# Memory-token transposes spread over two query projections, and an early drain of the first FFN gate tile

A Trainium2 kernel in raw Bass, reviewed for correctness before it was run.

## The reference

~~~python
import math, functools
import jax, jax.numpy as jnp
from jax import lax
import numpy as np
D_MODEL = 1024
BATCH = 1
SEQ = 1024
DEPTH = 1
DEC_BATCH = 8
DEC_SEQ = 1
PAST_LEN = 8192
PAGE_SIZE = 128
MLA_HEADS = 8
MLA_NOPE = 64
MLA_ROPE = 32
MLA_VDIM = 64
Q_LORA = 384
KV_LORA = 256
HG_HEADS = 4
HG_DK = 128
HG_DV = 128
HG_CHUNK = 32
MLA_WIDTH = MLA_HEADS * MLA_VDIM
HG_QK = HG_HEADS * HG_DK
HG_WIDTH = HG_HEADS * HG_DV
MIX_WIDTH = MLA_WIDTH + HG_WIDTH
OFF_CKV = Q_LORA
OFF_KR = OFF_CKV + KV_LORA
OFF_HG = OFF_KR + MLA_ROPE
IN_COLS = OFF_HG + 2 * HG_QK + 2 * HG_WIDTH
MEM_TOKENS = 256
MEM_HEADS = 4
MEM_HDIM = 128
D_FF = 2816
CONV_W = 3
Q_BLOCK = 128
ROPE_BASE = 10000.0
EPS = 1e-6
kernel_name = 'hybrid_mla_hgrn2_decode_step'
def rms_norm(x, g):
    xf = x.astype(jnp.float32)
    y = xf * lax.rsqrt(jnp.mean(xf * xf, axis=-1, keepdims=True) + EPS)
    return (y * g.astype(jnp.float32)).astype(x.dtype)
def rope(x, pos):
    half = x.shape[-1] // 2
    inv = ROPE_BASE ** (-jnp.arange(half, dtype=jnp.float32) / half)
    ang = pos[:, None] * inv[None, :]
    ang = ang.reshape(ang.shape[:1] + (1,) * (x.ndim - 3) + ang.shape[1:])
    cos, sin = jnp.cos(ang), jnp.sin(ang)
    xf = x.astype(jnp.float32)
    x1, x2 = xf[..., :half], xf[..., half:]
    return jnp.concatenate([x1 * cos - x2 * sin, x1 * sin + x2 * cos], axis=-1).astype(x.dtype)
def mla_prompt_attention(q_nope, q_rope, c_kv, k_rope, w_uk, w_uv):
    B, T = c_kv.shape[:2]
    k_nope = jnp.einsum('btl,lhn->bthn', c_kv, w_uk)
    v = jnp.einsum('btl,lhv->bthv', c_kv, w_uv)
    scale = (MLA_NOPE + MLA_ROPE) ** -0.5
    qb = math.gcd(T, Q_BLOCK)
    key_pos = jnp.arange(T)
    def block(i):
        s0 = i * qb
        qn = lax.dynamic_slice_in_dim(q_nope, s0, qb, axis=1)
        qr = lax.dynamic_slice_in_dim(q_rope, s0, qb, axis=1)
        s = (jnp.einsum('bqhn,bkhn->bhqk', qn, k_nope)
             + jnp.einsum('bqhr,bkr->bhqk', qr, k_rope)).astype(jnp.float32) * scale
        q_pos = s0 + jnp.arange(qb)
        s = jnp.where(key_pos[None, :] <= q_pos[:, None], s, -jnp.inf)
        p = jax.nn.softmax(s, axis=-1).astype(v.dtype)
        return jnp.einsum('bhqk,bkhv->bqhv', p, v)
    out = lax.map(block, jnp.arange(T // qb))
    return out.transpose(1, 0, 2, 3, 4).reshape(B, T, MLA_HEADS, MLA_VDIM)
def mla_sample_attention(q_nope, q_rope, c_kv, k_rope, ckv_past, krope_past, w_uk, w_uv):
    T = c_kv.shape[1]
    P = ckv_past.shape[1]
    scale = (MLA_NOPE + MLA_ROPE) ** -0.5
    q_lat = jnp.einsum('bthn,lhn->bthl', q_nope, w_uk)
    s_past = (jnp.einsum('bthl,bpl->bhtp', q_lat, ckv_past)
              + jnp.einsum('bthr,bpr->bhtp', q_rope, krope_past))
    s_new = (jnp.einsum('bthl,bsl->bhts', q_lat, c_kv)
             + jnp.einsum('bthr,bsr->bhts', q_rope, k_rope))
    causal = jnp.tril(jnp.ones((T, T), dtype=bool))
    s_new = jnp.where(causal, s_new.astype(jnp.float32), -jnp.inf)
    s = jnp.concatenate([s_past.astype(jnp.float32), s_new], axis=-1) * scale
    p = jax.nn.softmax(s, axis=-1).astype(c_kv.dtype)
    lat = (jnp.einsum('bhtp,bpl->bthl', p[..., :P], ckv_past)
           + jnp.einsum('bhts,bsl->bthl', p[..., P:], c_kv))
    return jnp.einsum('bthl,lhv->bthv', lat, w_uv)
def hgrn2_scan(q, k, v, log_f, s0):
    B, T, H, DK = q.shape
    DV = v.shape[-1]
    c = math.gcd(T, HG_CHUNK)
    n = T // c
    def to_chunks(a):
        return a.astype(jnp.float32).reshape(B, n, c, H, a.shape[-1]).transpose(1, 0, 3, 2, 4)
    qc, kc, vc, gc = to_chunks(q), to_chunks(k), to_chunks(v), to_chunks(log_f)
    mask = jnp.tril(jnp.ones((c, c), dtype=bool))
    def step(S, inp):
        qi, ki, vi, gi = inp
        b = jnp.cumsum(gi, axis=-2)
        q_t = qi * jnp.exp(b)
        a = jnp.einsum('bhtd,bhsd->bhts', q_t, ki * jnp.exp(-b))
        a = jnp.where(mask, a, 0.0)
        o = jnp.einsum('bhts,bhsv->bhtv', a, vi) + jnp.einsum('bhtd,bhdv->bhtv', q_t, S)
        decay = jnp.exp(b[..., -1, :])
        S = decay[..., None] * S + jnp.einsum('bhsd,bhsv->bhdv', ki * jnp.exp(b[..., -1:, :] - b), vi)
        return S, o
    S, o = lax.scan(step, s0.astype(jnp.float32), (qc, kc, vc, gc))
    o = o.transpose(1, 0, 3, 2, 4).reshape(B, T, H, DV)
    return o, S
def hgrn2_group(zh, lb, g_norm, s0):
    B, T, _ = zh.shape
    q = zh[..., :HG_QK].reshape(B, T, HG_HEADS, HG_DK)
    f_raw = zh[..., HG_QK:2 * HG_QK].astype(jnp.float32)
    i_in = zh[..., 2 * HG_QK:2 * HG_QK + HG_WIDTH].reshape(B, T, HG_HEADS, HG_DV)
    gate = zh[..., 2 * HG_QK + HG_WIDTH:]
    f = lb + (1.0 - lb) * jax.nn.sigmoid(f_raw)
    k = (1.0 - f).reshape(B, T, HG_HEADS, HG_DK)
    log_f = jnp.log(f).reshape(B, T, HG_HEADS, HG_DK)
    o, S = hgrn2_scan(q, k, i_in, log_f, s0)
    o = rms_norm(o, g_norm).reshape(B, T, HG_WIDTH) * jax.nn.silu(gate.astype(jnp.float32))
    return o.astype(zh.dtype), S
def memory_kv(mem, g_mem, w_mk, w_mv):
    m = rms_norm(mem, g_mem)
    k = jnp.einsum('bmd,dhe->bmhe', m, w_mk)
    v = jnp.einsum('bmd,dhe->bmhe', m, w_mv)
    return k, v
def memory_attention(h, mem_k, mem_v, w_mq, w_mo):
    q = jnp.einsum('btd,dhe->bthe', h, w_mq)
    s = jnp.einsum('bthe,bmhe->bhtm', q, mem_k).astype(jnp.float32) * (MEM_HDIM ** -0.5)
    p = jax.nn.softmax(s, axis=-1).astype(mem_v.dtype)
    o = jnp.einsum('bhtm,bmhe->bthe', p, mem_v)
    return jnp.einsum('bthe,hed->btd', o, w_mo)
def conv_ffn(h, prefix, w_up, conv_w, conv_b, w_down):
    T = h.shape[1]
    ab = jnp.einsum('btd,df->btf', h, w_up)
    a, gate_in = ab[..., :D_FF], ab[..., D_FF:]
    ext = jnp.concatenate([prefix.astype(a.dtype), a], axis=1)
    conv = conv_b
    for tap in range(CONV_W):
        conv = conv + ext[:, tap:tap + T] * conv_w[tap]
    y = jnp.einsum('btf,fd->btd', jax.nn.silu(conv) * gate_in, w_down)
    return y, ext[:, T:]
def trunk_layer(x, start, mla_attend, s0, conv_prefix, mem_k, mem_v, p):
    B, T, _ = x.shape
    pos = jnp.arange(T, dtype=jnp.float32) + start
    h = rms_norm(x, p['norm_mix'])
    z = jnp.einsum('btd,dc->btc', h, p['w_in'])
    c_q = rms_norm(z[..., :OFF_CKV], p['norm_q'])
    c_kv = rms_norm(z[..., OFF_CKV:OFF_KR], p['norm_kv'])
    k_rope = rope(z[..., OFF_KR:OFF_HG], pos)
    q = jnp.einsum('btc,chd->bthd', c_q, p['w_uq'])
    q_nope, q_rope = q[..., :MLA_NOPE], rope(q[..., MLA_NOPE:], pos)
    o_mla = mla_attend(q_nope, q_rope, c_kv, k_rope).reshape(B, T, MLA_WIDTH)
    o_hg, s_new = hgrn2_group(z[..., OFF_HG:], p['lb'], p['norm_hg'], s0)
    x = x + jnp.einsum('btc,cd->btd', jnp.concatenate([o_mla, o_hg], axis=-1), p['w_out'])
    x = x + memory_attention(rms_norm(x, p['norm_memx']), mem_k, mem_v, p['w_mq'], p['w_mo'])
    y, conv_tail = conv_ffn(rms_norm(x, p['norm_ffn']), conv_prefix, p['w_up'], p['conv_w'], p['conv_b'], p['w_down'])
    x = x + y
    return x, c_kv, k_rope, s_new, conv_tail
def setup_inputs(seed: int = 0) -> dict:
    key = jax.random.key(seed)
    ks = iter(jax.random.split(key, 48))
    def nrm(shape, scale):
        return jax.random.normal(next(ks), shape, jnp.float32) * scale
    def gain(shape):
        return 1.0 + 0.01 * jax.random.normal(next(ks), shape, jnp.float32)
    n_pages = PAST_LEN // PAGE_SIZE
    n_used = DEC_BATCH * n_pages
    n_pool = n_used + max(1, n_used // 4)
    page_table = jax.random.permutation(next(ks), n_pool)[:n_used].reshape(DEC_BATCH, n_pages).astype(jnp.int32)
    return {
        'x_prompt': nrm((BATCH, SEQ, D_MODEL), 1.0),
        'x_sample': nrm((DEC_BATCH, DEC_SEQ, D_MODEL), 1.0),
        'mem_prompt': nrm((BATCH, MEM_TOKENS, D_MODEL), 1.0),
        'cache_ckv': nrm((DEPTH, n_pool, PAGE_SIZE, KV_LORA), 1.0),
        'cache_krope': nrm((DEPTH, n_pool, PAGE_SIZE, MLA_ROPE), 1.0),
        'page_table': page_table,
        'cache_mem_k': nrm((DEPTH, DEC_BATCH, MEM_TOKENS, MEM_HEADS, MEM_HDIM), 1.0),
        'cache_mem_v': nrm((DEPTH, DEC_BATCH, MEM_TOKENS, MEM_HEADS, MEM_HDIM), 1.0),
        'state_hgrn': nrm((DEPTH, DEC_BATCH, HG_HEADS, HG_DK, HG_DV), 0.5),
        'state_conv': nrm((DEPTH, DEC_BATCH, CONV_W - 1, D_FF), 1.0),
        'norm_mix': gain((DEPTH, D_MODEL)),
        'w_in': nrm((DEPTH, D_MODEL, IN_COLS), D_MODEL ** -0.5),
        'norm_q': gain((DEPTH, Q_LORA)),
        'norm_kv': gain((DEPTH, KV_LORA)),
        'w_uq': nrm((DEPTH, Q_LORA, MLA_HEADS, MLA_NOPE + MLA_ROPE), Q_LORA ** -0.5),
        'w_uk': nrm((DEPTH, KV_LORA, MLA_HEADS, MLA_NOPE), KV_LORA ** -0.5),
        'w_uv': nrm((DEPTH, KV_LORA, MLA_HEADS, MLA_VDIM), KV_LORA ** -0.5),
        'hg_lb_raw': nrm((DEPTH + 1, HG_QK), 0.1),
        'norm_hg': gain((DEPTH, HG_DV)),
        'w_out': nrm((DEPTH, MIX_WIDTH, D_MODEL), MIX_WIDTH ** -0.5),
        'norm_memx': gain((DEPTH, D_MODEL)),
        'norm_mem': gain((DEPTH, D_MODEL)),
        'w_mq': nrm((DEPTH, D_MODEL, MEM_HEADS, MEM_HDIM), D_MODEL ** -0.5),
        'w_mk': nrm((DEPTH, D_MODEL, MEM_HEADS, MEM_HDIM), D_MODEL ** -0.5),
        'w_mv': nrm((DEPTH, D_MODEL, MEM_HEADS, MEM_HDIM), D_MODEL ** -0.5),
        'w_mo': nrm((DEPTH, MEM_HEADS, MEM_HDIM, D_MODEL), (MEM_HEADS * MEM_HDIM) ** -0.5),
        'norm_ffn': gain((DEPTH, D_MODEL)),
        'w_up': nrm((DEPTH, D_MODEL, 2 * D_FF), D_MODEL ** -0.5),
        'conv_w': nrm((DEPTH, CONV_W, D_FF), CONV_W ** -0.5),
        'conv_b': nrm((DEPTH, D_FF), 0.01),
        'w_down': nrm((DEPTH, D_FF, D_MODEL), D_FF ** -0.5),
        'norm_final': gain((D_MODEL,)),
    }
def reference(x_prompt, x_sample, mem_prompt, cache_ckv, cache_krope, page_table, cache_mem_k, cache_mem_v,
              state_hgrn, state_conv, norm_mix, w_in, norm_q, norm_kv, w_uq, w_uk, w_uv, hg_lb_raw, norm_hg,
              w_out, norm_memx, norm_mem, w_mq, w_mk, w_mv, w_mo, norm_ffn, w_up, conv_w, conv_b, w_down,
              norm_final):
    lb_all = jnp.cumsum(jax.nn.softmax(hg_lb_raw.astype(jnp.float32), axis=0), axis=0)
    past_len = page_table.shape[1] * cache_ckv.shape[2]
    bp, db = x_prompt.shape[0], x_sample.shape[0]
    xp, xs = x_prompt, x_sample
    ckv_p_l, kr_p_l, mk_p_l, mv_p_l, s_p_l, cv_p_l = [], [], [], [], [], []
    ckv_s_l, kr_s_l, s_s_l, cv_s_l = [], [], [], []
    for l in range(DEPTH):
        p = {'norm_mix': norm_mix[l], 'w_in': w_in[l], 'norm_q': norm_q[l], 'norm_kv': norm_kv[l],
             'w_uq': w_uq[l], 'lb': lb_all[l], 'norm_hg': norm_hg[l], 'w_out': w_out[l],
             'norm_memx': norm_memx[l], 'w_mq': w_mq[l], 'w_mo': w_mo[l], 'norm_ffn': norm_ffn[l],
             'w_up': w_up[l], 'conv_w': conv_w[l], 'conv_b': conv_b[l], 'w_down': w_down[l]}
        mk_p, mv_p = memory_kv(mem_prompt, norm_mem[l], w_mk[l], w_mv[l])
        attend_p = functools.partial(mla_prompt_attention, w_uk=w_uk[l], w_uv=w_uv[l])
        s0_p = jnp.zeros((bp, HG_HEADS, HG_DK, HG_DV), jnp.float32)
        pre_p = jnp.zeros((bp, CONV_W - 1, D_FF), x_prompt.dtype)
        xp, ckv_p, kr_p, s_p, cv_p = trunk_layer(xp, 0, attend_p, s0_p, pre_p, mk_p, mv_p, p)
        ckv_past = cache_ckv[l, page_table].reshape(db, past_len, KV_LORA)
        kr_past = cache_krope[l, page_table].reshape(db, past_len, MLA_ROPE)
        attend_s = functools.partial(mla_sample_attention, ckv_past=ckv_past, krope_past=kr_past,
                                     w_uk=w_uk[l], w_uv=w_uv[l])
        xs, ckv_s, kr_s, s_s, cv_s = trunk_layer(xs, past_len, attend_s, state_hgrn[l], state_conv[l],
                                                 cache_mem_k[l], cache_mem_v[l], p)
        ckv_p_l.append(ckv_p)
        kr_p_l.append(kr_p)
        mk_p_l.append(mk_p)
        mv_p_l.append(mv_p)
        s_p_l.append(s_p.astype(x_prompt.dtype))
        cv_p_l.append(cv_p)
        ckv_s_l.append(ckv_s)
        kr_s_l.append(kr_s)
        s_s_l.append(s_s.astype(state_hgrn.dtype))
        cv_s_l.append(cv_s.astype(state_conv.dtype))
    y_prompt = rms_norm(xp, norm_final)
    y_sample = rms_norm(xs, norm_final)
    return (y_prompt, y_sample,
            jnp.stack(ckv_p_l), jnp.stack(kr_p_l), jnp.stack(mk_p_l), jnp.stack(mv_p_l),
            jnp.stack(s_p_l), jnp.stack(cv_p_l),
            jnp.stack(ckv_s_l), jnp.stack(kr_s_l), jnp.stack(s_s_l), jnp.stack(cv_s_l))
_drawn_inputs = setup_inputs
def setup_inputs(seed=0):
    import zlib
    import numpy as np
    out = dict(_drawn_inputs(seed))
    spreads = {}
    factors = {'cache_ckv': 4.517,
     'cache_krope': 8.0,
     'norm_mix': 5.396,
     'norm_q': 8.0,
     'norm_kv': 15.488,
     'norm_hg': 23.032,
     'norm_memx': 25.217,
     'norm_mem': 17.327,
     'norm_ffn': 31.348,
     'conv_b': 38.427,
     'norm_final': 33.59}
    for name, (base, spread) in spreads.items():
        noise = np.random.default_rng([zlib.crc32(name.encode()), seed]).standard_normal(out[name].shape)
        drawn = base * np.exp(spread * noise) if base else spread * noise
        out[name] = __import__('jax').numpy.asarray(drawn.astype(out[name].dtype))
    for name, factor in factors.items():
        out[name] = (out[name] * factor).astype(out[name].dtype)
    return out
~~~

## The kernel before

This version passed the check below.

Parts that the change does not touch are left out, as marked.

~~~python
from contextlib import ExitStack
import numpy as np
import concourse.bass as bass
from concourse import mybir
ALU = mybir.AluOpType
ACT = mybir.ActivationFunctionType
AX = mybir.AxisListType.X
F32 = mybir.dt.float32
F32R = mybir.dt.float32r
I32 = mybir.dt.int32
U32 = mybir.dt.uint32
P = 128
D = 1024
KD = D // P
T = 1024
NT = T // P
NS = 8
TT = T + NS
NCH = 3
CH = TT // NCH
PAGE = 128
NPG = 64
H = 8
NOPE, ROPE, VD = 64, 32, 64
QK = NOPE + ROPE
QL, KVL = 384, 256
KQ, KV = QL // P, KVL // P
HG = 4
DK = 128
CK = 32
IN_COLS = 2720
OFF_CKV = QL
OFF_KR = OFF_CKV + KVL
OFF_HG = OFF_KR + ROPE
MT = 256
MH = 4
ME = MH * P
FF = 2816
NF = FF // P
CW = 3
EPS = 1e-6
XMIN = -87.0
EMAX = 4e18
SCALE = float(QK) ** -0.5
MSCALE = float(P) ** -0.5
NEG = -1e30
GP = 16
NG = NPG // GP
GT = NS * NG
FPARTS = [range(0, 5), range(5, 10), range(10, 14), range(14, 18), range(18, 22)]
FSLOTS = 6
KSLOTS = 5
def build_program(nc, i, o):
    ctx = ExitStack()
    with ctx:
# ... lines 56 to 86 left out
        XT = keep("XT", [P, KD, TT])
# ... lines 88 to 94 left out
        SQ = keep("SQ", [P, TT])
        SS = keep("SS", [P, TT])
        S1 = top[0]
        A0 = top[0]
        XH = keep("XH", [P, KD, TT], F32R)
        XL = keep("XL", [P, KD, TT], F32R)
        A1 = B0 = top[0]
        B1 = 229344
        PS = ctx.enter_context(nc.psum_tensor("PS", [P, 8, 512], F32))
# ... lines 104 to 111 left out
        SB = at("SB", [P, NS, P], F32, S0 + 4128)
        OTMP = at("OTMP", [P, NS, P], F32, S0 + 3 * 4128)
# ... lines 114 to 135 left out
        KPT = at("KPT", [P, KSLOTS, 1024], F32, W0)
        KRT = at("KRT", [P, 2, 512], F32, W0 + KSLOTS * 4096)
# ... lines 138 to 145 left out
        LS, WD = dsm[:, 584:648], dsm[0:NS, 648:712]
# ... lines 147 to 150 left out
        BH, BL = place(B0, B1, ("BH", [P, KD, TT], F32R), ("BL", [P, KD, TT], F32R))
        qm, MKT, MV = place(A0, A1, ("qm", [P, MH, TT], F32), ("MKT", [P, MH, MT], F32), ("MV", [P, 2, ME], F32))
        M0 = A0 + MH * TT * 4 + 8192
        mraw0, mraw1, memT, mh, ml, mvT = place(M0, A1, ("mraw0", [P, D], F32), ("mraw1", [P, D], F32), ("memT", [P, KD, MT], F32),
                                                ("mh", [P, KD, MT], F32R), ("ml", [P, KD, MT], F32R), ("mvT", [P, MH, MT], F32))
        mraw = [mraw0, mraw1]
        omh, oml, Pm0, Pm1, = place(M0, A1, ("omh", [P, MH, TT], F32R), ("oml", [P, MH, TT], F32R),
                                    ("Pm0", [P, 2, MT], F32), ("Pm1", [P, 2, MT], F32))
# ... lines 159 to 164 left out
        PTm, sK = [PTm0, PTm1], [sK0, sK1]
        acth, actl, ab, ct, cu = place(A0, A1, ("acth", [P, FSLOTS, TT], F32R), ("actl", [P, FSLOTS, TT], F32R),
                                       ("ab", [P, TT + 2], F32), ("ct", [P, TT], F32), ("cu", [P, TT], F32))
        XG, *yst = place(B0, B1, ("XG", [P, KD, TT], F32), *[(f"yst{n}", [P, D], F32) for n in range(4)])
        cvs, = place(B0 + KD * TT * 4, B1, ("cvs", [10, FF], F32))
        def rows_of(h):
            return smp[:, 24 + 16 * (h % 2):40 + 16 * (h % 2)]
        def sem(name):
            return ctx.enter_context(nc.semaphore(name))
# ... lines 174 to 201 left out
        qs_set, prod_done, s_max, s_exp, s_new2 = sem("qs_set"), sem("prod_done"), sem("s_max"), sem("s_exp"), sem("s_new2")
        ab_new, conv_new, conv_exp, act_new, act_hi, act_lo = [sem(n) for n in ("ab_new", "conv_new", "conv_exp", "act_new", "act_hi", "act_lo")]
        tail_out = sem("tail_out")
        y_out = [sem(f"y_out{n}") for n in range(4)]
# ... lines 206 to 296 left out
        for n in range(NT + 1):
# ... lines 298 to 301 left out
            for half in range(2):
                use(("x", n, half), [(2 * n + half) % 8], "sv"[half])
        rec_bank = [0]
        def use_rec(key, by):
# ... lines 306 to 343 left out
        for p2 in range(H // 2):
            use_dense(("uk", p2), "s")
        for n in range(0, NT, 2):
            use(("ckvo", n), [6], "v")
        use("kro", [7], "s")
        use("ckvs", [6], "v")
        use("krs", [7], "s")
        units = [(q, h) for q in range(NT) for h in range(H)]
        def plan_s(u):
            q, h = u
            use(("S", u), [2 * (h % 2)] if q < 4 else [2 * (h % 2), 2 * (h % 2) + 1], "s")
        plan_s(units[0]), plan_s(units[1])
        for n, u in enumerate(units):
            for half in range(1 if u[0] < 4 else 2):
                use(("pt", u, half), [4 + half], "sv"[half])
            if n + 2 < len(units):
                plan_s(units[n + 2])
            if u[1] % 2:
                use(("po", u[0], u[1] // 2), [6 + u[1] // 2 % 2], "s")
        for n in range(4):
            use(("wk", n), [n], "sv"[n % 2])
        use("qlat", [4], "v")
        def plan_parts(g):
            use(("pp", g, 0), [0, 1], "s")
            use(("pp", g, 1), [2, 3], "s")
        plan_parts(0)
        use(("ps", 0), [4], "s")
        for g in range(GT):
            use(("gpt", g), [7], "s")
            if g + 1 < GT:
                plan_parts(g + 1)
            use(("go", g), [6], "s")
            if g + 1 < GT:
                use(("ps", g + 1), [4 + (g + 1) % 2], "s")
        use("m1", [0], "v")
        use("snew", [1], "v")
        use("m2", [2], "v")
        use("fin", [3], "v")
        use("oT", [4], "v")
        for c in range(KD):
            use_dense(("out", c))
        for h in range(MH):
            use_dense(("mq", h))
            if h == 0:
                use_stat("stat_memx")
                for m in range(2):
                    for half in range(2):
                        use(("mx", m, half), [6 + half], "sv"[half])
        use("stat_mem", [6], "s")
        for n, name in enumerate(("mk", "mv")):
            for h in range(MH):
                use((name, h), [(4 * n + h) % 6], "v")
        for m in range(2):
            use(("mko", m), [6 + m], "s")
        for m in range(2):
            use(("mvt", m), [m], "s")
        use("qs", [2], "v")
        munits = [(q, hp) for q in range(NT) for hp in range(MH // 2)]
        def plan_ms(n):
            use(("ms", n), [n % 2], "s")
        plan_ms(0), plan_ms(1)
        for n in range(len(munits)):
            use(("mpt", n), [2 + n % 2], "s")
            if n + 2 < len(munits):
                plan_ms(n + 2)
            use(("mpo", n), [4 + n % 2], "v")
            if n % 2 == 0:
                use(("qb", n // 2), [6], "v")
        use("sct", [6], "s")
        use("spt", [7], "v")
        use("spv", [0, 1], "v")
        use("spo", [4], "v")
        for c in range(KD):
            use_dense(("mo", c))
        for kind, what in ffn_order():
            if kind == "up":
                use_dense(("a", what))
                if what == 0:
                    use_stat("stat_ffn")
                use_dense(("b", what))
            else:
                if what == (len(FPARTS) - 1, 0):
                    for f in range(0, NF, 4):
                        use(("tail", f), [6 + f // 4 % 2], "s")
                use_dense(("down", *what))
        use("rtok", [6], "s")
        for n in range(NT + 1):
            for half in range(2):
                use(("y", n, half), [(2 * n + half) % 6], "sv"[half])
        x_dram = i["x_prompt"][0].rearrange("(n p) d -> n p d", p=P)
        xs_dram = i["x_sample"].rearrange("b t d -> (b t) d")
        CONSTS = 1 + 4 + 9 + 2 + 2
# ... lines 436 to 456 left out
        def _(sp):
# ... lines 458 to 477 left out
            for j in range(2, len(jobs)):
# ... lines 479 to 492 left out
                if j == job_no[("mq", 0)]:
                    full(sp, ("out", KD - 1))
                    for m in range(2):
                        sp.dma_start(mraw[m][:, :], i["mem_prompt"][0, m * P:m * P + P]).then_inc(mem_in, 16)
                if j == job_no[("mv", 3)]:
                    full(sp, ("mq", MH - 1))
# ... lines 499 to 523 left out
        def _(gp):
# ... lines 525 to 540 left out
            def load_pages(g):
# ... lines 542 to 545 left out
                for dst, rows in ((rc, ckv_rows), (rk, kr_rows)):
                    gp.indirect_dma_start(out=dst[g % 4][:, :, :].rearrange("p t l -> p (t l)"), out_offset=None, in_=rows,
                                          in_offset=at_).then_inc(page_in[g % 4], 16)
            gp.memset(ones[:, :], 1.0).then_inc(ones_set, 1)
# ... lines 550 to 558 left out
        def _(pe):
# ... lines 560 to 562 left out
            def end(ins, stream="d"):
                ins.then_inc(psum_full[stream], 1)
            def dense(name, hi, lo, ready, n=CH, m=P, order=None, tile=lambda t: t, then=lambda t: None):
                j, k = job_no[name], jobs[job_no[name]][1]
                begin(name)
                pe.wait_ge(w_split, j + 1)
                wh, wl = wtile(whi, j), wtile(wlo, j)
                for t in order or range(k):
# ... lines 571 to 577 left out
                    if t == last:
                        end(ins)
                    then(t)
            def column_sums(key, src):
                begin(key)
# ... lines 583 to 592 left out
            def sample_sums(stage):
                key = ("stat_" + stage, "samples")
                begin(key)
                end(pe.matmul(bank(key)[:, 0:NS], ones[:, :], SS[:, T:TT], start=True, stop=True))
            def turn(key, tiles):
                begin(key)
                at_ = 0
# ... lines 600 to 605 left out
            for n in range(NT + 1):
                if n == 4:
                    pe.wait_ge(consts_in, 16 * CONSTS)
                    turn("cst", [crow[:, :], cvrow[:, :]])
                    turn("scv", [scrow[:, f * P:f * P + P] for f in range(NF)])
                    pe.wait_ge(pg_new, 1)
                    turn("idx", [SB[0:GT, 0, :]])
                w = P if n < NT else NS
                pe.wait_ge(x_in[n % 4], 16 * (n // 4 + 1))
                for half in range(2):
                    turn(("x", n, half), [xstage[n % 4][0:w, (4 * half + k) * P:(4 * half + k + 1) * P] for k in range(4)])
            pe.wait_ge(ones_set, 2)
            def mix_ready(k):
                pe.wait_ge(lo_done, k + 1)
            def hg_turn_keys(h, half):
                pe.wait_ge(qk_new, h + 1)
                turn(("tk", h, half), [t2[:, (4 * half + n) * P:(4 * half + n + 1) * P] for n in range(4)])
            def hg_turn_values(h, half):
                emptied(pe, ("i", h))
# ... lines 625 to 656 left out
            def hg_turn_out(h, half):
                emptied(pe, ("o", h, half))
                turn(("ot", h, half), [AT[:, half, n, :] for n in range(4)])
            def hg_sample_turn(h):
                begin(("ts", h))
# ... lines 662 to 675 left out
            def hg_sample_turn_out(h):
                pe.wait_ge(os_new, h + 1)
                turn(("sot", h), [OTMP[0:NS, 0, :]])
            def recurrence(h, slot):
                if slot in (0, 1):
                    hg_turn_keys(h, slot)
                elif slot == 2:
                    hg_scores(h, 0)
                elif slot in (3, 4):
                    hg_turn_values(h, slot - 3)
                elif slot == 5:
                    hg_scores(h, 1)
                elif slot in (6, 7, 8, 9):
                    hg_update(h, 0, slot - 6)
                elif slot == 10:
                    hg_sample_turn(h)
                elif slot in (11, 12):
                    hg_sample_update(h, slot - 11)
                elif slot == 14:
                    hg_out(h, 0)
                elif slot == 15:
                    hg_update(h, 1, 0)
                elif slot == 17:
                    hg_update(h, 1, 1)
                elif slot == 18:
                    hg_turn_out(h, 0)
                elif slot in (19, 20):
                    hg_update(h, 1, slot - 17)
                elif slot in (21, 22):
                    hg_sample_out(h, slot - 21)
                elif slot == 24:
                    hg_out(h, 1)
                elif slot == 27:
                    hg_turn_out(h, 1)
                elif slot == 29:
                    hg_sample_turn_out(h)
            for h in range(HG):
                for n, name in enumerate(("f", "g", "q", "i")):
                    dense((name, h), XH, XL, mix_ready, then=lambda t: recurrence(h - 1, 8 * n + t) if h
                          else sample_sums("mix") if (name, t) == ("g", 0) else None)
                    if (name, h) == ("f", 0):
                        prompt_sums("mix")
            for n, name in enumerate((("ckv", 0), ("ckv", 1), "kr", ("cq", 0))):
                dense(name, XH, XL, mix_ready, then=lambda t: recurrence(HG - 1, 8 * n + t))
            dense(("cq", 1), XH, XL, mix_ready)
            pe.wait_ge(kv_sum, 1)
            column_sums("stat_kv", SS)
            dense(("cq", 2), XH, XL, mix_ready)
            for h in range(H):
                dense(("uq", h), cqh, cql, lambda t: pe.wait_ge(lo_done, hi_before["q"] + t + 1))
                if h == 0:
                    pe.wait_ge(ss_done, ss_before["q"] + KQ - 1)
# ... lines 728 to 735 left out
            for p2 in range(H // 2):
                dense(("uk", p2), ckh, ckl, lambda t: pe.wait_ge(kv_lo, t + 1))
            for n in range(0, NT, 2):
                turn(("ckvo", n), [ckvT[:, c, m * P:m * P + P] for m in (n, n + 1) for c in range(KV)])
            begin("kro")
            for n in range(NT):
                ins = pe.transpose(bank("kro")[:, n * ROPE:n * ROPE + ROPE], trig[96:P, n * P:n * P + P], ident[96:P, 96:P])
            end(ins)
            turn("ckvs", [ckvT[:, c, T:TT] for c in range(KV)])
            begin("krs")
            end(pe.transpose(bank("krs")[0:NS, 0:ROPE], trig[96:P, T:TT], ident[96:P, 96:P]))
# ... lines 747 to 756 left out
            def turn_probabilities(n, u):
# ... lines 758 to 760 left out
                for half in range(halves):
                    turn(("pt", u, half), [Pr[n % 2][:, m * P:m * P + P] for m in range(4 * half, min(q + 1, 4 * half + 4))])
            def attention_values(n, u):
                q, h = u
# ... lines 765 to 786 left out
            for n in range(4):
                turn(("wk", n), [wuk[:, c, (2 * n + hh) * NOPE:(2 * n + hh + 1) * NOPE] for hh in range(2) for c in range(KV)])
            begin("qlat")
            for n in range(4):
# ... lines 791 to 829 left out
            def turn_weights(g):
                emptied(pe, ("ps", g))
                turn(("gpt", g), [Ps[g % 2][:, n * P:n * P + P] for n in range(4)])
            def group_values(g):
                key = ("go", g)
# ... lines 835 to 841 left out
                end(ins)
            pe.wait_ge(part_zero, 1)
            part_scores(0)
            sum_scores(0)
            for g in range(GT):
                if g + 1 < GT:
                    part_scores(g + 1)
                else:
                    turn_weights(g)
                group_values(g)
                if g + 1 < GT:
                    sum_scores(g + 1)
            pe.wait_ge(seq_o, NS)
            turn("m1", [nmS])
            begin("snew")
            for c in range(KV):
                pe.matmul(bank("snew")[0:NS, 0:64], small[:, 8 * c:8 * c + 8], qlat[:, c, :, :].rearrange("p b h -> p (b h)"),
                          start=(c == 0), stop=False, skip_group_check=True)
            end(pe.matmul(bank("snew")[0:NS, 0:64], krs0, qr[0:ROPE, :, :], start=False, stop=True, skip_group_check=True))
            pe.wait_ge(c_diff, 1)
            turn("m2", [expd])
            pe.wait_ge(ls_new, 1)
            begin("fin")
            fin = bank("fin")
            pe.matmul(fin[:, 0:64], ones[:, :], LS, start=True, stop=False, skip_group_check=True)
            pe.matmul(fin[:, 0:64], ones[0:NS, :], WD, start=False, stop=True, skip_group_check=True)
            pe.matmul(fin[:, 64:128], ones[0:NS, :], WD, start=True, stop=True, skip_group_check=True)
            for c in range(KV):
                for b in range(NS):
                    ins = pe.matmul(fin[:, P + c * 64 + b * H:P + c * 64 + b * H + H], Oacc[:, b, c * P:c * P + P], sel[:, :],
                                    start=True, stop=True, skip_group_check=True)
            end(ins)
            pe.wait_ge(lat_new, 1)
            begin("oT")
            for p2 in range(H // 2):
                for c in range(KV):
                    ins = pe.matmul(bank("oT")[:, p2 * 16:p2 * 16 + 16], wuv[:, c, p2 * P:p2 * P + P], lat[:, c, :, 2 * p2:2 * p2 + 2],
                                    start=(c == 0), stop=(c == KV - 1))
            end(ins)
            order = [4, 5, 6, 7, 0, 1, 2, 3]
            for c in range(KD):
                dense(("out", c), CHi, CLo, lambda t: pe.wait_ge(cat_lo, order.index(t) + 1), order=order)
            def memory_turns(t):
                if t == 0:
                    sample_sums("memx")
                elif t == 1:
                    pe.wait_ge(mem_in, 32)
                    for m in range(2):
                        for half in range(2):
                            turn(("mx", m, half), [mraw[m][:, (4 * half + k) * P:(4 * half + k + 1) * P] for k in range(4)])
            for h in range(MH):
                dense(("mq", h), BH, BL, lambda t: pe.wait_ge(lo_done, hi_before["memx"] + t + 1),
                      then=memory_turns if h == 1 else lambda t: None)
                if h == 0:
                    prompt_sums("memx")
            pe.wait_ge(ss_done, ss_before["mem"] + KD - 1)
            begin("stat_mem")
            end(pe.matmul(bank("stat_mem")[:, 0:MT], ones[:, :], SS[:, 0:MT], start=True, stop=True))
            for name in ("mk", "mv"):
                for h in range(MH):
                    dense((name, h), mh, ml, lambda t: pe.wait_ge(lo_done, hi_before["mem"] + t + 1), n=MT)
            for m in range(2):
                emptied(pe, ("mk", MH - 1))
                turn(("mko", m), [MKT[:, h, m * P:m * P + P] for h in range(MH)])
            for m in range(2):
                emptied(pe, ("mv", MH - 1))
                turn(("mvt", m), [mvT[:, h, m * P:m * P + P] for h in range(MH)])
            begin("qs")
            for h in range(MH):
                ins = pe.transpose(bank("qs")[0:NS, h * P:h * P + P], qm[:, h, T:TT], ident[:, :])
            end(ins)
            def memory_scores(n):
                q, hp = munits[n]
                key = ("ms", n)
                begin(key)
                for hh in range(2):
                    h = 2 * hp + hh
                    ins = pe.matmul(bank(key)[:, hh * MT:hh * MT + MT], qm[:, h, q * P:q * P + P], MKT[:, h, :], start=True, stop=True)
                end(ins)
            memory_scores(0)
            memory_scores(1)
            for n, (q, hp) in enumerate(munits):
                pe.wait_ge(m_new, n + 1)
                turn(("mpt", n), [Pm[n % 2][:, hh, m * P:m * P + P] for hh in range(2) for m in range(2)])
                if n + 2 < len(munits):
                    memory_scores(n + 2)
                key = ("mpo", n)
                begin(key)
                emptied(pe, ("mpt", n))
                for hh in range(2):
                    for m in range(2):
                        h = 2 * hp + hh
                        ins = pe.matmul(bank(key)[:, hh * P:hh * P + P], MV[:, m, h * P:h * P + P], PTm[n % 2][:, 2 * hh + m, :],
                                        start=(m == 0), stop=(m == 1))
                end(ins)
# ... lines 937 to 946 left out
            pe.wait_ge(s_new2, 1)
            turn("spt", [scr[0:32, m * P:m * P + P] for m in range(2)])
            emptied(pe, "spt")
            pe.wait_ge(sv_in, 16 * NS)
# ... lines 951 to 965 left out
            for c in range(KD):
                dense(("mo", c), omh, oml, lambda t: None)
            for kind, what in ffn_order():
                if kind == "up":
                    for name in ("a", "b"):
                        dense((name, what), BH, BL, lambda t: pe.wait_ge(lo_done, hi_before["ffn"] + t + 1),
                              then=lambda t: sample_sums("ffn") if (name, what, t) == ("b", 0, 0) else None)
                        if (name, what) == ("a", 0):
                            prompt_sums("ffn")
                else:
                    part = FPARTS[what[0]]
                    if what == (len(FPARTS) - 1, 0):
                        emptied(pe, ("b", NF - 1))
                        for f in range(0, NF, 4):
                            turn(("tail", f), [atail[:, k, :] for k in range(f, min(f + 4, NF))])
                    dense(("down", *what), acth, actl, lambda t: pe.wait_ge(act_lo, part[t] + 1), tile=lambda t: part[t] % FSLOTS)
            pe.wait_ge(ss_done, ss_before["final"] + KD - 1)
            begin("rtok")
# ... lines 984 to 997 left out
        def _(act):
# ... lines 999 to 1049 left out
            split_and_square("mix", 0, XT, XH, x_ready, KD)
            rstd_columns("mix", RB1[:, :], D)
            def turned_out(h, name, half, dst):
                key = (name, h, half)
# ... lines 1054 to 1124 left out
            act.wait_ge(hst_out, 16 * HG)
            rstd_rows("stat_kv", RB2[:, :], KVL)
            act.wait_ge(rstd_new, 2)
            split_and_square("q", 40, cqr, cqh, lambda k: emptied(act, ("cq", k)), KQ)
# ... lines 1129 to 1275 left out
            for f in range(NF):
                act.wait_ge(conv_new, f + 1)
                act.activation(cu[:, :], cu[:, :], ACT.Exp, scale=-1.0).then_inc(conv_exp, 1)
                act.wait_ge(act_new, f + 1)
                act.activation(acth[:, f % FSLOTS, :], ct[:, :], ACT.Copy).then_inc(act_hi, 1)
            for f in range(0, NF, 4):
                w = (min(f + 4, NF) - f) * P
# ... lines 1283 to 1303 left out
        def _(ve):
# ... lines 1305 to 1345 left out
            split_no, added = [0], [0]
            def split_and_sum(gain, src, hi, lo, n, before=lambda k: None):
                w = src.shape[2]
                for k in range(n):
# ... lines 1350 to 1379 left out
            refined = [0]
            def scaled(key, out, r):
                full(ve, key)
                take_now(ve.tensor_tensor(by3(out), chunks(key), by3(r), ALU.mult))
# ... lines 1384 to 1476 left out
            def hg_sample_norm(h):
                ve.wait_ge(os_rstd, h + 1)
                ve.tensor_scalar(OTMP[0:NS, 0, :], OTMP[0:NS, 0, :], OTMP[0:NS, 2, 1:2], None, ALU.mult).then_inc(os_new, 1)
            def hg_sample_gated(h):
                key = ("sot", h)
# ... lines 1482 to 1538 left out
            step(ve.tensor_tensor(trig[96:P, :], trig[96:P, :], cqr[96:P, 2, :], ALU.add))
            ve.tensor_tensor(trig[96:P, :], trig[96:P, :], RB1[96:P, :], ALU.mult).then_inc(krT_new, 1)
            scaled(("cq", 0), cqr[:, 0, :], RB1[:, :])
            ve.wait_ge(kv_sq, 2)
# ... lines 1543 to 1545 left out
            for c in range(KV):
                ve.scalar_tensor_tensor(out=ckvT[:, c, :], in0=ckvT[:, c, :], scalar=gains[:, 43 + c:44 + c], in1=RB2[:, :],
                                        op0=ALU.mult, op1=ALU.mult).then_inc(kv_new, 1)
            scaled(("cq", 2), cqr[:, 2, :], RB1[:, :])
            split_and_sum(40, cqr, cqh, cql, KQ)
            refine("stat_q", RB1)
            step(ve.scalar_tensor_tensor(out=trig[0:64, :], in0=trig[0:64, :], scalar=SCALE, in1=RB1[0:64, :], op0=ALU.mult, op1=ALU.mult))
            for h in range(H):
                key = ("uq", h)
                full(ve, key)
                ve.scalar_tensor_tensor(out=by3(qT[0:64, h, :]), in0=chunks(key, 0, 64), scalar=SCALE, in1=by3(RB1[0:64, :]),
                                        op0=ALU.mult, op1=ALU.mult)
                ve.tensor_tensor(by3(qT[64:96, h, :]), chunks(key, 64, 96), by3(trig[0:32, :]), ALU.mult)
# ... lines 1559 to 1583 left out
            def softmax_scale(n, u):
                w = (u[0] + 1) * P
                emptied(ve, ("S", u))
                step(ve.reciprocal(small[:, 104 + n % 4:105 + n % 4], small[:, 100 + n % 4:101 + n % 4]))
                ve.tensor_scalar(Pr[n % 2][:, 0:w], Pr[n % 2][:, 0:w], small[:, 104 + n % 4:105 + n % 4], None, ALU.mult).then_inc(p_new, 1)
            softmax_max(0, units[0])
            softmax_max(1, units[1])
# ... lines 1591 to 1703 left out
            split_and_sum(8, XT, BH, BL, KD, residual(("out",)))
            refine("stat_memx", RB1)
            def queries_out(h):
                key = ("mq", h)
                full(ve, key)
                take(ve.scalar_tensor_tensor(out=by3(qm[:, h, :]), in0=chunks(key), scalar=MSCALE, in1=by3(RB1[:, :]), op0=ALU.mult, op1=ALU.mult))
            queries_out(0)
            for m in range(2):
                key = ("mx", m, 1)
                full(ve, key)
                take(ve.tensor_copy(memT[:, 4:8, m * P:m * P + P], bank(key).rearrange("p (k t) -> p k t", k=4)))
            split_and_sum(16, memT, mh, ml, KD, lambda k: emptied(ve, ("mx", 1, k // 4)))
            for h in range(1, MH):
                queries_out(h)
            refine("stat_mem", RB2, MT)
            for name, dst in (("mk", MKT), ("mv", mvT)):
                for h in range(MH):
                    key = (name, h)
                    full(ve, key)
                    take(ve.tensor_tensor(dst[:, h, :], bank(key)[:, 0:MT], RB2[:, 0:MT], ALU.mult))
            full(ve, "qs")
            take_now(ve.tensor_copy(QS[0:NS, :], bank("qs")[0:NS, :]))
# ... lines 1726 to 1737 left out
            memory_scale(0)
            for n, (q, hp) in enumerate(munits):
                if n + 1 < len(munits):
                    memory_scale(n + 1)
                if n + 2 < len(munits):
                    memory_max(n + 2)
                ve.wait_ge(om_hi, n + 1)
                take(ve.tensor_tensor(oml[:, 2 * hp:2 * hp + 2, q * P:q * P + P], bank(("mpo", n))[:, 0:2 * P].rearrange("p (h q) -> p h q", h=2),
                                      omh[:, 2 * hp:2 * hp + 2, q * P:q * P + P], ALU.subtract))
                if n % 2 == 0:
                    b = n // 2
                    full(ve, ("qb", b))
                    ve.wait_ge(sk_in[b % 2], 16 * (b // 2 + 1))
                    take_now(ve.tensor_tensor(prod[:, :, :], sK[b % 2][:, :, :], bc(bank(("qb", b)), 1, 2), ALU.mult))
                    ve.tensor_reduce(sc[:, :, MH * b:MH * b + MH], prod[:, :, :].rearrange("p t (h e) -> p t h e", h=MH), AX, ALU.add).then_inc(prod_done, 1)
                    ve.wait_ge(prod_done, b + 1)
            full(ve, "sct")
            ve.tensor_reduce(small[0:32, 40:41], bank("sct")[0:32, 0:MT], AX, ALU.max, negate=True).then_inc(s_max, 1)
            emptied(ve, "sct")
            step(ve.reciprocal(small[0:32, 42:43], small[0:32, 41:42]))
            ve.tensor_scalar(scr[0:32, :], scr[0:32, :], small[0:32, 42:43], None, ALU.mult).then_inc(s_new2, 1)
            full(ve, "spt")
            take(ve.tensor_copy(pm[:, :, :].rearrange("p m n -> p (m n)"), bank("spt")[:, 0:64]))
            full(ve, "spv")
            take(ve.tensor_copy(prod[:, :, :], PS[:, uses["spv"][1][0]:uses["spv"][1][0] + 2, :]))
            ve.wait_ge(om_hi, len(munits) + 1)
            take(ve.tensor_tensor(oml[:, :, T:TT], bank("spo")[:, 0:32].rearrange("p (h b) -> p h b", b=NS), omh[:, :, T:TT], ALU.subtract))
            split_and_sum(24, XT, BH, BL, KD, residual(("mo",)))
            refine("stat_ffn", RB1)
            step(ve.memset(ab[:, 0:2], 0.0))
            def tap(out, in0, f, t, **kw):
                return ve.scalar_tensor_tensor(out=out, in0=in0, scalar=convc[:, t * NF + f:t * NF + f + 1], in1=out, op0=ALU.mult, op1=ALU.add)
            def ffn_tile(f):
                scaled(("a", f), ab[:, 2:TT + 2], RB1[:, :])
                ve.tensor_copy(atail[:, f, :], ab[:, T:TT + 2])
                step(ve.tensor_scalar(ct[:, :], ab[:, 2:TT + 2], convc[:, 2 * NF + f:2 * NF + f + 1], convc[:, 3 * NF + f:3 * NF + f + 1], ALU.mult, ALU.add))
                step(tap(ct[:, 0:T], ab[:, 1:T + 1], f, 1))
                tap(ct[:, 0:T], ab[:, 0:T], f, 0)
                rows = sconv[:, f, :].rearrange("p (b r) -> p r b", r=2)
                step(tap(ct[:, T:TT], rows[:, 1, :], f, 1))
                step(tap(ct[:, T:TT], rows[:, 0, :], f, 0))
                ve.tensor_scalar(cu[:, :], ct[:, :], XMIN, None, ALU.max).then_inc(conv_new, 1)
                ve.wait_ge(conv_exp, f + 1)
                step(ve.tensor_scalar(cu[:, :], cu[:, :], 1.0, None, ALU.add))
                step(ve.reciprocal(cu[:, :], cu[:, :]))
                step(ve.tensor_tensor(ct[:, :], ct[:, :], cu[:, :], ALU.mult))
                scaled(("b", f), cu[:, :], RB1[:, :])
                ve.tensor_tensor(ct[:, :], ct[:, :], cu[:, :], ALU.mult).then_inc(act_new, 1)
                ve.wait_ge(act_hi, f + 1)
                ve.tensor_tensor(actl[:, f % FSLOTS, :], ct[:, :], acth[:, f % FSLOTS, :], ALU.subtract).then_inc(act_lo, 1)
                ve.wait_ge(act_lo, f + 1)
            last = len(FPARTS) - 1
            for kind, what in ffn_order():
                if kind == "up":
                    ffn_tile(what)
                elif what[0] < last:
                    residual(("down", what[0]))(what[1])
            split_and_sum(32, XT, XG, None, KD, residual(("down", last)))
            emptied(ve, "rtok")
            for n in range(NT + 1):
                w = P if n < NT else NS
                key = ("y", n, 1)
                full(ve, key)
                if n == 0:
                    ve.wait_ge(tail_out, 32)
                if n >= 4:
                    ve.wait_ge(y_out[n % 4], 16 * (n // 4))
                take(ve.tensor_scalar(yst[n % 4][0:w, 512:D], bank(key)[0:w, :], small[0:w, n:n + 1], None, ALU.mult))
_INS = ['x_prompt', 'x_sample', 'mem_prompt', 'cache_ckv', 'cache_krope', 'page_table', 'cache_mem_k', 'cache_mem_v',
        'state_hgrn', 'state_conv', 'norm_mix', 'w_in', 'norm_q', 'norm_kv', 'w_uq', 'w_uk', 'w_uv', 'hg_lb_raw', 'norm_hg',
        'w_out', 'norm_memx', 'norm_mem', 'w_mq', 'w_mk', 'w_mv', 'w_mo', 'norm_ffn', 'w_up', 'conv_w', 'conv_b', 'w_down',
        'norm_final']
_OUTS = [("y_prompt", (1, T, D)), ("y_sample", (NS, 1, D)), ("ckv_prompt", (1, 1, T, KVL)), ("krope_prompt", (1, 1, T, ROPE)),
         ("mem_k_prompt", (1, 1, MT, MH, P)), ("mem_v_prompt", (1, 1, MT, MH, P)), ("hgrn_prompt", (1, 1, HG, DK, P)),
         ("conv_prompt", (1, 1, 2, FF)), ("ckv_sample", (1, NS, 1, KVL)), ("krope_sample", (1, NS, 1, ROPE)),
         ("hgrn_sample", (1, NS, HG, DK, P)), ("conv_sample", (1, NS, 2, FF))]
def _constants():
    r, c = np.arange(P)[:, None], np.arange(P)[None, :]
    half = ROPE // 2
    inv = np.float32(10000.0) ** (-np.arange(half, dtype=np.float32) / np.float32(half))
    pos = np.concatenate([np.arange(T), np.full(NS, NPG * PAGE)]).astype(np.float32)
    ang = inv.astype(np.float32)[:, None] * pos[None, :]
    cos, sin = np.cos(ang).astype(np.float32), np.sin(ang).astype(np.float32)
    half_, h, b4 = (a.reshape(1, -1) for a in np.meshgrid(range(2), range(MH), range(4), indexing="ij"))
    return {
        "selv": (r == 32 * b4 + MH * (4 * half_ + b4) + h).astype(np.float32),
        "ident": np.eye(P, dtype=np.float32),
        "causal": np.where(c > r, NEG, 0.0).astype(np.float32),
        "hmask": ((r // CK == c // CK) & (r <= c)).astype(np.uint32),
        "sel": ((r % 32) == np.arange(8)[None, :]).astype(np.float32),
        "rowof": (r % 8).astype(np.float32),
        "trig": np.concatenate([cos, cos, -sin, sin]),
    }
def kernel(**inputs):
# ... lines 1832 to 1836 left out
    for name, a in arrays.items():
        ins[name] = nc.dram_tensor(f"in_{name}_dram", a.shape, mybir.dt.from_np(a.dtype), kind="ExternalInput").ap()
    for name, shape in _OUTS:
        outs[name] = nc.dram_tensor(f"out_{name}_dram", shape, F32, kind="ExternalOutput").ap()
# ... lines 1841 to 1844 left out
~~~

## The change

The four PSUM turns of the raw memory tokens used to sit together inside the second memory-query projection. They are now split so that token block 0 is turned during `("mq", 1)` and block 1 during `("mq", 2)`, which gives the two engines that drain banks 6 and 7 a projection's worth of time between the pairs. In the FFN, the first gate tile is scaled into the idle `RB2` while ScalarE computes the first exponential. Its three PSUM banks then come free earlier, and VectorE has work during that wait.

~~~diff
--- before.py
+++ after.py
@@ -382,14 +382,14 @@
         use("oT", [4], "v")
         for c in range(KD):
             use_dense(("out", c))
         for h in range(MH):
+            if h in (1, 2):
+                for half in range(2):
+                    use(("mx", h - 1, half), [6 + half], "sv"[half])
             use_dense(("mq", h))
             if h == 0:
                 use_stat("stat_memx")
-                for m in range(2):
-                    for half in range(2):
-                        use(("mx", m, half), [6 + half], "sv"[half])
         use("stat_mem", [6], "s")
         for n, name in enumerate(("mk", "mv")):
             for h in range(MH):
                 use((name, h), [(4 * n + h) % 6], "v")
@@ -880,19 +880,18 @@
             end(ins)
             order = [4, 5, 6, 7, 0, 1, 2, 3]
             for c in range(KD):
                 dense(("out", c), CHi, CLo, lambda t: pe.wait_ge(cat_lo, order.index(t) + 1), order=order)
-            def memory_turns(t):
-                if t == 0:
+            def memory_turns(h, t):
+                if (h, t) == (1, 0):
                     sample_sums("memx")
-                elif t == 1:
+                elif (h, t) in ((1, 1), (2, 0)):
                     pe.wait_ge(mem_in, 32)
-                    for m in range(2):
-                        for half in range(2):
-                            turn(("mx", m, half), [mraw[m][:, (4 * half + k) * P:(4 * half + k + 1) * P] for k in range(4)])
+                    for half in range(2):
+                        turn(("mx", h - 1, half), [mraw[h - 1][:, (4 * half + k) * P:(4 * half + k + 1) * P] for k in range(4)])
             for h in range(MH):
                 dense(("mq", h), BH, BL, lambda t: pe.wait_ge(lo_done, hi_before["memx"] + t + 1),
-                      then=memory_turns if h == 1 else lambda t: None)
+                      then=lambda t: memory_turns(h, t))
                 if h == 0:
                     prompt_sums("memx")
             pe.wait_ge(ss_done, ss_before["mem"] + KD - 1)
             begin("stat_mem")
@@ -1776,14 +1775,17 @@
                 rows = sconv[:, f, :].rearrange("p (b r) -> p r b", r=2)
                 step(tap(ct[:, T:TT], rows[:, 1, :], f, 1))
                 step(tap(ct[:, T:TT], rows[:, 0, :], f, 0))
                 ve.tensor_scalar(cu[:, :], ct[:, :], XMIN, None, ALU.max).then_inc(conv_new, 1)
+                if f == 0:
+                    scaled(("b", f), RB2[:, :], RB1[:, :])
                 ve.wait_ge(conv_exp, f + 1)
                 step(ve.tensor_scalar(cu[:, :], cu[:, :], 1.0, None, ALU.add))
                 step(ve.reciprocal(cu[:, :], cu[:, :]))
                 step(ve.tensor_tensor(ct[:, :], ct[:, :], cu[:, :], ALU.mult))
-                scaled(("b", f), cu[:, :], RB1[:, :])
-                ve.tensor_tensor(ct[:, :], ct[:, :], cu[:, :], ALU.mult).then_inc(act_new, 1)
+                if f:
+                    scaled(("b", f), cu[:, :], RB1[:, :])
+                ve.tensor_tensor(ct[:, :], ct[:, :], cu[:, :] if f else RB2[:, :], ALU.mult).then_inc(act_new, 1)
                 ve.wait_ge(act_hi, f + 1)
                 ve.tensor_tensor(actl[:, f % FSLOTS, :], ct[:, :], acth[:, f % FSLOTS, :], ALU.subtract).then_inc(act_lo, 1)
                 ve.wait_ge(act_lo, f + 1)
             last = len(FPARTS) - 1
~~~

## The check

The check is the build for the chip, then a run in the instruction-level simulator with its race detector on. The run must end, and the outputs must be finite and agree with the reference within bounds. The ways it can end:

A. it passes
B. a data race: two accesses to the same memory (SBUF, PSUM or DRAM) that nothing orders, a PSUM bank conflict among them
C. a semaphore race: a wait that different increments can meet, or an increment or clear that is not ordered with a wait and can change what the wait sees
D. deadlock or hang: instructions wait on each other for ever, whether the build finds the cycle, the simulator stops, or the run times out
E. NaN or inf turns up in an output or on the way
F. wrong values: finite, but they differ from the reference by more than the check allows
G. a read of memory that was never written or still holds another tile's data, or an access out of bounds
H. the build refuses the kernel: no space, an operand or instruction that the hardware rules do not allow, or a check of the builder such as low-precision accumulation
I. the chip stops the program with an error

## The review, before the run

The helpers `use`, `begin`, `full`, `take` and `emptied` are not shown, so their contract has to be read from their callers. `end` increments `psum_full[stream]` with no key. `take(...)` receives only an instruction, and for `mpo` it is called without a preceding `full`. Draining is therefore most plausibly one running count per engine ("s" or "v"). `emptied(e, key)` then waits for the number `key` received in plan order. Each engine must take its tiles in the order of the `use` calls.

**PE order against plan.** The plan is now mq0, stat_memx, mx(0,0), mx(0,1), mq1, mx(1,0), mx(1,1), mq2, mq3. PE ends the samples sum and mx(0,·) inside mq1, and mx(1,·) inside mq2, each before that projection's own end. The `psum_full` numbers match. `then=lambda t: memory_turns(h, t)` runs during its own trip, so the late binding of `h` is harmless.

**ScalarE order.** No mq tile belongs to "s", so its mx order is still (0,0), (1,0). Safe.

**VectorE order against plan.** Let mq0 have "v" number N.
- The old plan gave mx(0,1)=N+1, mx(1,1)=N+2, mq1=N+3.
- The new plan gives mx(0,1)=N+1, mq1=N+2, mx(1,1)=N+3, mq2=N+4, mq3=N+5.
- The VectorE program is untouched: `queries_out(0)`, then the `for m in range(2)` loop taking `("mx", m, 1)`, then `split_and_sum(16, memT, ...)`, and only then `for h in range(1, MH): queries_out(h)`. Its takes are mq0=N, mx(0,1)=N+1, mx(1,1)=N+2, mq1=N+3.

At least two waits now carry the wrong number.

1. `split_and_sum(16, memT, mh, ml, KD, lambda k: emptied(ve, ("mx", 1, k // 4)))` reaches k=4 and waits for "v" ≥ N+3. VectorE has made N+2 takes. The increment to N+3 comes from `queries_out(1)`, later in the same in-order stream, so VectorE waits on itself. PE finishes what it can and stops at `pe.wait_ge(ss_done, ss_before["mem"] + KD - 1)`. ScalarE and the DMA queues stall behind that.

2. If dense tiles alternate between two sets of three banks, mq3 reuses mq1's banks. Its `begin` would wait for N+2, which the take of mx(1,1) satisfies while mq1 is still unread. That would be an overwrite, but VectorE never reaches the read of mq1, so the hang comes first.

**Reaching that point.** `full(ve, ("mx", 1, 1))` needs mq1 ended and mq2's first step done. mq2 plausibly reuses mq0's banks, already taken. `begin` of mx(1,·) needs mx(0,·) emptied, and both engines do that first. The run therefore gets as far as k=4.

**`mem_in`.** The wait for 32 occurs twice on a count that stays there, after both `mraw` loads. Safe.

**FFN, order.** For f=0 the takes are still a0, then b0. `full(b0)` needs only PE work that does not depend on `conv_exp`. `conv_new` has already been incremented, so ScalarE proceeds. No cycle.

**FFN, `RB2`.** Its last visible readers are the mk/mv scalings on VectorE. It spans TT columns, as its use against `ckvT[:, c, :]` shows. `scaled` ends in `take_now`, which appears to order the write before the final multiply. For f>0 the code is as before. The one open point is whether an unseen tile aliases `RB2`.

**Numerics.** The same products are formed from the same operands. The transposes are unchanged.

The place that deserves the least trust is the pairing of the new `use(("mx", h - 1, half), ...)` position with VectorE's unchanged drain order. The remaining doubt is whether the hidden helpers count per engine. Every other visible plan section follows its consumer's order, which supports that reading.

Chances: A 4%, B 6%, C 1%, D 84%, E 1%, F 2%, G 1%, H 1%, I 0%.

Forecast: D

## The result

The version deadlocked.

~~~text
DeadlockException: Deadlock detected!
simulate(): machine quiescent with 19 timeline(s) still parked — deadlock:
  core 0 I-1136: parked on SemWait { wait: SyncWait { sync_type: semaphore, id: 100, ant_name: Some("dense_full"), wait_mode: sem_ge_imm, wait_value: Some(456), wait_reg: None }, receive_overhead_ns: 35 }
  core 0 I-1138: parked on DeviceAcquire { device: Engine { engine: Pool, component: WAIT_STAGE }, role: OTHER, parts: DeviceParts { mask: 65535, mode: 0 } }
  core 0 I-1140: parked on DeviceAcquire { device: Engine { engine: Pool, component: WAIT_STAGE }, role: OTHER, parts: DeviceParts { mask: 65535, mode: 0 } }
  core 0 I-17919: parked on SemWait { wait: SyncWait { sync_type: semaphore, id: 102, ant_name: Some("freed_v"), wait_mode: sem_ge_imm, wait_value: Some(99), wait_reg: None }, receive_overhead_ns: 8 }
  core 0 I-17921: parked on DeviceAcquire { device: Engine { engine: Activation, component: WAIT_STAGE }, role: OTHER, parts: DeviceParts { mask: 65535, mode: 0 } }
  core 0 I-17923: parked on DeviceAcquire { device: Engine { engine: Activation, component: WAIT_STAGE }, role: OTHER, parts: DeviceParts { mask: 65535, mode: 0 } }
  core 0 I-17925: parked on DeviceAcquire { device: Engine { engine: Activation, component: WAIT_STAGE }, role: OTHER, parts: DeviceParts { mask: 65535, mode: 0 } }
  core 0 I-17927: parked on DeviceAcquire { device: Engine { engine: Activation, component: WAIT_STAGE }, role: OTHER, parts: DeviceParts { mask: 65535, mode: 0 } }
  core 0 I-17929: parked on DeviceAcquire { device: Engine { engine: Activation, component: WAIT_STAGE }, role: OTHER, parts: DeviceParts { mask: 65535, mode: 0 } }
  core 0 I-17931: parked on DeviceAcquire { device: Engine { engine: Activation, component: WAIT_STAGE }, role: OTHER, parts: DeviceParts { mask: 65535, mode: 0 } }
  core 0 I-17933: parked on DeviceAcquire { device: Engine { engine: Activation, component: WAIT_STAGE }, role: OTHER, parts: DeviceParts { mask: 65535, mode: 0 } }
  core 0 I-17935: parked on DeviceAcquire { device: Engine { engine: Activation, component: WAIT_STAGE }, role: OTHER, parts: DeviceParts { mask: 65535, mode: 0 } }
  core 0 I-17942: parked on DeviceAcquire { device: Engine { engine: Activation, component: ISSUE_QUEUE }, role: OTHER, parts: DeviceParts { mask: 65535, mode: 0 } }
  core 0 I-20495: parked on SemWait { wait: SyncWait { sync_type: semaphore, id: 102, ant_name: Some("freed_v"), wait_mode: sem_ge_imm, wait_value: Some(99), wait_reg: None }, receive_
~~~

## The repair

A later version passed the same check. Against the failing version:

~~~diff
--- before.py
+++ after.py
@@ -1702,23 +1702,25 @@
                 return add
             split_and_sum(8, XT, BH, BL, KD, residual(("out",)))
             refine("stat_memx", RB1)
             def queries_out(h):
                 key = ("mq", h)
                 full(ve, key)
                 take(ve.scalar_tensor_tensor(out=by3(qm[:, h, :]), in0=chunks(key), scalar=MSCALE, in1=by3(RB1[:, :]), op0=ALU.mult, op1=ALU.mult))
             queries_out(0)
             for m in range(2):
+                if m:
+                    queries_out(m)
                 key = ("mx", m, 1)
                 full(ve, key)
                 take(ve.tensor_copy(memT[:, 4:8, m * P:m * P + P], bank(key).rearrange("p (k t) -> p k t", k=4)))
             split_and_sum(16, memT, mh, ml, KD, lambda k: emptied(ve, ("mx", 1, k // 4)))
-            for h in range(1, MH):
+            for h in range(2, MH):
                 queries_out(h)
             refine("stat_mem", RB2, MT)
             for name, dst in (("mk", MKT), ("mv", mvT)):
                 for h in range(MH):
                     key = (name, h)
                     full(ve, key)
                     take(ve.tensor_tensor(dst[:, h, :], bank(key)[:, 0:MT], RB2[:, 0:MT], ALU.mult))
             full(ve, "qs")
             take_now(ve.tensor_copy(QS[0:NS, :], bank("qs")[0:NS, :]))
~~~

## Which parts matter

Each of these was run through the same check:

- only the part of the repair at lines 1711 to 1711 (from `key = ("mx", m, 1)`) of the failing version: failed with a data race ("PsumBankConflict: PSUM bank conflict (core 0): DVE READ(PS) and the earlier PE WRITE(PS) both use PSUM bank 3, partitions 0-31, and nothing orders them: the earlier instruction is PE instruction #6317 and engine DVE is only synchronized with PE instructions through #6253. Two engines may not access one 2048-byte PSUM bank within the same 32-partition quadrant at the same time, reads included and whether or not their bytes overlap (here partitions 0-127 on PE and 0-127 on DVE): the bank is one single-ported RAM per partition and the hardware does not arbi")
- only the part of the repair at lines 1715 to 1715 (from `for h in range(1, MH):`) of the failing version: deadlocked, as before

## Why

**The fault.** VectorE's releases of the "v" PSUM tiles are counted in one semaphore, which the tool calls `freed_v`. Each "v" tile takes its number from its place in the plan, so VectorE must release tiles in plan order. The change moved the plan but left VectorE's releases of these tiles in their old order.

Give `("mq", 0)` the "v" number N. The new plan puts `use(("mx", h - 1, half), ...)` before each `use_dense(("mq", h))` for h = 1, 2:

- Plan: mq0 = N, mx(0,1) = N+1, mq1 = N+2, mx(1,1) = N+3, mq2 = N+4, mq3 = N+5.
- VectorE: `queries_out(0)` makes N. The `for m in range(2)` loop makes N+1 with mx(0,1) and N+2 with mx(1,1).

Next in VectorE's code order comes the waiter, `split_and_sum(16, memT, mh, ml, KD, lambda k: emptied(ve, ("mx", 1, k // 4)))`. At k = 4 it waits for mx(1,1)'s number, N+3, with the count at N+2. The missing increment is in the statement after it, `for h in range(1, MH): queries_out(h)`, on the same engine. VectorE therefore waits for its own later instruction.

**The message.** Two rows are parked on `freed_v` with `wait_value: Some(99)`, which fits N+3 = 99. The absolute 99 cannot be counted, because parts of the plan are left out. One row is followed by Activation WAIT_STAGE rows and is probably ScalarE waiting for the same half of `memT`. The other, I-20495, fits VectorE's wait. PE would then stop at `pe.wait_ge(ss_done, ss_before["mem"] + KD - 1)`, and the `dense_full` wait ahead of the Pool rows would follow from that. The text breaks off, so PE's own row is not shown.

**The repair.** `if m: queries_out(m)` inside the `m` loop releases mq1 between mx(0,1) and mx(1,1). `for h in range(2, MH)` stops mq1 from being taken a second time. The takes become N, N+1, N+2 (mq1), N+3 (mx(1,1)), N+4, N+5, which is the plan. This cures the fault, because each release again brings the count to its own tile's number, which is what the waiters wait for.

**The runs of parts.**
- With only the `range(2, MH)` line, mq1 is never taken. The count is still N+2 at the wait, and the run deadlocks as before.
- With only the insertion, the wait is met, but `queries_out(1)` then runs again and rereads mq1's banks. Its `full` has long been satisfied, and the first take allowed PE to reuse the banks. The result is the bank 3 conflict of a DVE read with a PE write. If a dense tile issues nine matmuls per step, the seven steps of mq2 left after mx(1,1) are 63 instructions. The next one, the 64th, would be mq3's first, and #6317 − #6253 is 64. The inner loop is left out, so this is a fit and not a proof.

Both parts of the repair are needed.

**Not involved.** The new PE turns, and the FFN change that scales `("b", 0)` into `RB2`, stand unchanged in the version that passed.

**Not settled.** Which job the 456 of `dense_full` stands for is unknown. In the failing run, mq3's `begin` may also have passed on the N+2 that mx(1,1) supplied and overwritten the unread mq1. No message printed above names it.

## On a chip

It would hang on a chip too: VectorE would wait for an increment that stands later in its own stream. The Trainium skill, "TensorE: Matmul & The Clock Gate", gives that engine's queue as strict FIFO, and "Debugging Trainium Hangs" lists unsatisfiable semaphore waits as a usual cause of kernel hangs. The rest comes from the code; no run on a chip is shown.

## The review in hindsight

The review was right in both cause and letter. The deciding step was writing the "v" numbers of the old and new plan side by side and then walking VectorE's unchanged code for these tiles against them: "VectorE has made N+2 takes. The increment to N+3 comes from `queries_out(1)`, later in the same in-order stream".

It had inferred a single running release count per engine from how the hidden helpers are called. The tool's `freed_v` semaphore, with one absolute wait value, bears that out for the "v" tiles.

One detail is loose. It put the stall of ScalarE behind PE's `ss_done` wait. The tool shows a second wait on `freed_v` 99, most likely ScalarE's own. The printed call `split_and_square("q", 40, cqr, cqh, lambda k: emptied(act, ("cq", k)), KQ)` shows that ScalarE waits on such releases directly, and VectorE writes `memT[:, 4:8, ...]`.

Its second point was that mq3 could overwrite an unread mq1. No printed message of the failing run names it. The bank 3 conflict in the run of one part fits mq1 and mq3 sharing banks.

## What to carry to other kernels

Where PSUM releases are one running count per engine and each tile's number comes from a plan, moving a tile in the plan renumbers it and that engine's tiles between its old and its new place. Write out the plan order and each consumer's release order side by side, including engines whose code was not edited. Move a release rather than copy it: here the insertion alone turned the deadlock into a bank conflict, and the deletion alone left the deadlock.
